# A change to a kernel

A Trainium2 kernel in raw Bass. Each change is traced through the code before it is run; then its result is given, and at the end why.

## The inputs

From the reference program:

~~~python
D_MODEL = 1024
BATCH = 1
SEQ = 256
DEPTH = 2
N_EVEN = (DEPTH + 1) // 2
N_ODD = DEPTH // 2
A_WIDTH = D_MODEL // 2
A_GROUP = 128
A_GROUPS = A_WIDTH // A_GROUP
A_CHUNK = 128
LN_EPS = 1e-5
B_WIDTH = D_MODEL // 2
B_HEAD = 64
B_HEADS = B_WIDTH // B_HEAD
LORA_W = 64
LORA_A = 64
LORA_G = 128
GN_EPS = 64e-5
SHIFT_W = 3 * B_WIDTH + LORA_W + LORA_A + LORA_G
EVEN_IN = 2 * A_WIDTH + SHIFT_W
C_HEAD = 64
C_HEADS = D_MODEL // C_HEAD
C_PATTERNS = ((128, 1), (512, 4), (2048, 16))
Q_BLOCK = 128
NEG_INF = -1e30
D_FF = 2816
CONV_WIDTH = 3
RMS_EPS = 1e-6
N_EVEN_2 = (DEPTH + 1) // 2
N_ODD_2 = DEPTH // 2
N_SUB = 3
FFN_RES = 0.5
D_FF_2 = ((8 * D_MODEL // 3 + 127) // 128) * 128
POOL_WINDOWS = (2, 4, 8, 16)
POOL_GROUPS = len(POOL_WINDOWS)
POOL_DIM = D_MODEL // 2
POOL_GROUP_DIM = POOL_DIM // POOL_GROUPS
D_SSM = D_MODEL
SSD_HEADDIM = 64
SSD_HEADS = D_SSM // SSD_HEADDIM
SSD_GROUPS = 2
D_STATE = 128
CONV_K = 4
CONV_DIM = D_SSM + 2 * SSD_GROUPS * D_STATE
def setup_inputs(seed=0):
    out = dict(first_inputs(seed))
    for name, value in second_inputs(seed + 1).items():
        if name != "x":
            out[name + "_2"] = value
    for name, value in third_inputs(seed + 2).items():
        if name != "x":
            out[name + "_3"] = value
    return out
def setup_inputs(seed=0):
    import zlib
    import numpy as np
    out = dict(_drawn_inputs(seed))
    spreads = {}
    factors = {'ev_ln_g': 5.213,
     'ev_ln_b': 4.75,
     'ev_b_s': 3.521,
     'ev_w2': 6.523,
     'ev_a0': 2.914,
     'ev_k_k': 8.0,
     'ev_k_a': 6.025,
     'ev_gn_g': 6.441,
     'ev_gn_b': 5.47,
     'od_norm': 8.0,
     'pool_scale_2': 5.388,
     'ssd_conv_b_2': 6.823,
     'ssd_d_2': 6.97,
     'ssd_norm_g_2': 3.486,
     'mla_q_norm_g_2': 8.0,
     'mla_kv_norm_g_2': 7.605,
     'gla_out_norm_3': 3.205,
     'conv_b_3': 4.033}
    for name, (base, spread) in spreads.items():
        noise = np.random.default_rng([zlib.crc32(name.encode()), seed]).standard_normal(out[name].shape)
        drawn = base * np.exp(spread * noise) if base else spread * noise
        out[name] = jnp.asarray(drawn.astype(out[name].dtype))
    for name, factor in factors.items():
        out[name] = (out[name] * factor).astype(out[name].dtype)
    return out
~~~

## The kernel

This version passes the check below. Parts that the changes do not touch are left out, as marked.

~~~python
from contextlib import ExitStack
import numpy as np
import concourse.bass as bass
from concourse import mybir
F32 = mybir.dt.float32
F32R = mybir.dt.float32r
I32 = mybir.dt.int32
ALU = mybir.AluOpType
ACT = mybir.ActivationFunctionType
P = 128
T = 256
NCH = T // P
D = 1024
KD = D // P
# ... lines 15 to 17 left out
UNIT = TILES * P
SLOTS = 3
HALF_E = float(np.exp(-0.5))
STREAM = [
# ... lines 22 to 27 left out
STAGES = ['ev', 'ffn0', 'dil', 'ffn1', 'ffn2', 'ssd', 'ffn3', 'ffn4', 'mla', 'ffn5', 'gla', 'ffn6', 'fin3']
# ... lines 29 to 50 left out
CONSTS = [("ident", 128), ("eps", 4), ("tri", 256), ("ones", 128), ("blk64", 128)]
# ... lines 52 to 59 left out
def shape_constants():
# ... lines 61 to 64 left out
    c[:, CCOL["ident"]:CCOL["ident"] + P] = np.eye(P)
    c[:, CCOL["ones"]:CCOL["ones"] + P] = 1
# ... lines 67 to 72 left out
    pair = lev[:, 0].T
    def diagonal(m):
        return np.concatenate([m[:64, ..., :64], m[64:, ..., 64:]], 0)
    out["ev"] = np.concatenate([diagonal(pair), diagonal(lev[:, 1:6]).reshape(P, -1), diagonal(lev[:, 0]), diagonal(np.eye(P))], 1)
    out["ev_mid"] = np.concatenate([s <= t, s < t], 1).astype(int) - (s <= 63)
    tt, kk = np.arange(T)[:, None], np.arange(T)[None, :]
# ... lines 79 to 114 left out
def three_blocks(nc, dram, out, counts):
    S = Steps(counts)
    stack = ExitStack()
    with stack:
        def sb(name, shape, dt=F32):
            return stack.enter_context(nc.sbuf_tensor(name, shape, dt))
        def sem(name):
            return stack.enter_context(nc.semaphore(name))
        ring = sb("ring", [P, SLOTS, UNIT])
        w_hi = sb("w_hi", [P, SLOTS, UNIT], F32R)
        w_lo = sb("w_lo", [P, SLOTS, UNIT], F32R)
# ... lines 126 to 143 left out
        with ExitStack() as over:
            zs = over.enter_context(nc.sbuf_tensor("zs", [P, 2, 2, T], F32))
            acc = over.enter_context(nc.sbuf_tensor("acc", [P, 2, 2, T], F32))
            sil = over.enter_context(nc.sbuf_tensor("sil", [P, 2, T], F32))
# ... lines 148 to 150 left out
        with ExitStack() as over:
            over.enter_context(nc.sbuf_tensor("below", [P, mixed_size - 8 * T], F32))
            e_hi = over.enter_context(nc.sbuf_tensor("e_hi", [P, 4, T], F32R))
            e_lo = over.enter_context(nc.sbuf_tensor("e_lo", [P, 4, T], F32R))
        with ExitStack() as over:
            p_hi = over.enter_context(nc.sbuf_tensor("p_hi", [P, KD, T], F32R))
            over.enter_context(nc.sbuf_tensor("below_a", [P, T], F32))
            a_hi = over.enter_context(nc.sbuf_tensor("a_hi", [P, 4, T], F32R))
            a_lo = over.enter_context(nc.sbuf_tensor("a_lo", [P, 4, T], F32R))
            over.enter_context(nc.sbuf_tensor("below_p", [P, 10752 - 17 * T], F32))
            p_lo = over.enter_context(nc.sbuf_tensor("p_lo", [P, KD, T], F32R))
        with ExitStack() as over:
            over.enter_context(nc.sbuf_tensor("below_o", [P, 9728], F32))
            o_hi = over.enter_context(nc.sbuf_tensor("o_hi", [P, KD, T], F32R))
            o_lo = over.enter_context(nc.sbuf_tensor("o_lo", [P, KD, T], F32R))
        with ExitStack() as over:
            over.enter_context(nc.sbuf_tensor("below_n", [P, 17408], F32))
# ... lines 168 to 170 left out
        h_hi = sb("h_hi", [P, KD, T], F32R)
        h_lo = sb("h_lo", [P, KD, T], F32R)
        ps = [stack.enter_context(nc.psum_tensor(f"ps{i}", [P, 512], F32)) for i in range(8)]
        w_full = [sem(f"w_full{i}") for i in range(SLOTS)]
        hi_ready, unit_done = sem("hi_ready"), sem("unit_done")
        lo_ready = [sem(f"lo_ready{i}") for i in range(SLOTS)]
        z_free = sem("z_free")
        taps_done, silu_done, g_done = sem("taps_done"), sem("silu_done"), sem("g_done")
# ... lines 179 to 185 left out
        def after(name):
            return steps[name.split(":")[0]], S.at(name)
# ... lines 188 to 208 left out
        ones, ident, blk64, tri = C("ones"), C("ident"), C("blk64"), C("tri", 256)
        eps_at = {e: const[:, CCOL["eps"] + j:CCOL["eps"] + j + 1] for e, j in EPS_COL.items()}
        order = [n for n, _, _ in STREAM]
        kind = {n: k for n, k, _ in STREAM}
# ... lines 213 to 216 left out
        for name in order:
            zbase[name] = n
            n += count[name] if kind[name] == "A" else 22 if name in conv_ffns else 0
        nconv = {"ffn0": 0, "ffn1": 1, "ffn6": 2}
        def hi(act, n, i=0):
            if not isinstance(i, int) or n < UNITS:
                act.wait_ge(w_full[n % SLOTS], 16 * (n // SLOTS + 1) + i * 16)
                if n >= SLOTS:
                    act.wait_ge(unit_done, n - SLOTS + 1 + i * 3)
                act.activation(w_hi[:, n % SLOTS], ring[:, n % SLOTS], ACT.Copy).then_inc(hi_ready, 1)
        def lo(dve, n, i=0):
            if not isinstance(i, int) or n < UNITS:
                dve.wait_ge(hi_ready, n + 1 + i * 3)
                dve.tensor_tensor(w_lo[:, n % SLOTS], ring[:, n % SLOTS], w_hi[:, n % SLOTS],
                                  ALU.subtract).then_inc(lo_ready[n % SLOTS], 1)
        def first_hi(act, half):
            cols = slice(half * UNIT // 2, (half + 1) * UNIT // 2)
            act.wait_ge(*((load_sem("w0"), 16) if half == 0 else (w_full[0], 16)))
            done = act.activation(w_hi[:, 0, cols], ring[:, 0, cols], ACT.Copy)
            done.then_inc(*(step("act:ev.whi") if half == 0 else (hi_ready, 1)))
        def first_lo(eng, half):
            cols = slice(half * UNIT // 2, (half + 1) * UNIT // 2)
            eng.wait_ge(*(after("act:ev.whi") if half == 0 else (hi_ready, 1)))
            done = eng.tensor_tensor(w_lo[:, 0, cols], ring[:, 0, cols], w_hi[:, 0, cols], ALU.subtract)
            done.then_inc(*(step("dve:ev.wlo") if half == 0 else (lo_ready[0], 1)))
        def unit_by_kind(pe, n):
            def block(kind, k):
                act, w = (h_lo if kind == "lo" else h_hi)[:, k], w_lo if kind == "w_lo" else w_hi
                for b in range(2):
                    c = (2 * k + b) * P
                    done = pe.matmul(ps[n][:, b * T:(b + 1) * T], w[:, n, c:c + P], act, start=kind == "hi" and b == 0 and k == 0,
                                     stop=kind == "w_lo" and b == 1 and k == KD - 1, skip_group_check=True)
# ... lines 249 to 251 left out
            for k in range(KD):
                if n == 0:
                    pe.wait_ge(*after(f"act:ev.hi{k}"))
                    if k % 4 == 0:
                        pe.wait_ge(*(after("act:ev.whi") if k == 0 else (hi_ready, 1)))
                block("hi", k)
            for k in range(KD):
                if n == 0 and k % 2 == 0:
                    pe.wait_ge(*after(f"dve:ev.lo{k // 2}"))
                block("lo", k)
            for k in range(KD):
                if k % 4 == 0 and (n == 0 or k == 0):
                    pe.wait_ge(*(after("dve:ev.wlo") if n == 0 and k == 0 else (lo_ready[n], 1)))
                done = block("w_lo", k)
            done.then_inc(unit_done, 1)
        def lo_half(dve, n, half):
            cols = slice(half * UNIT // 2, (half + 1) * UNIT // 2)
            if half == 0:
                dve.wait_ge(hi_ready, n + 1)
            done = dve.tensor_tensor(w_lo[:, n % SLOTS, cols], ring[:, n % SLOTS, cols], w_hi[:, n % SLOTS, cols],
                                     ALU.subtract)
            if half == 1:
                done.then_inc(lo_ready[n % SLOTS], 1)
        def product(pe, o, w, a_hi, a_lo, first, last, **kw):
# ... lines 276 to 281 stand in the diff
            if parts:
                for k in range(ks):
                    pe.wait_ge(*after(f"act:{parts}.hi{k}"))
                    for b in range(2):
                        c, o = (2 * k + b) * P, ps[bank][:, b * T:(b + 1) * T]
                        pe.matmul(o, w_hi[:, s, c:c + P], h_hi[:, k], start=b == 0 and k == 0, stop=False,
                                  skip_group_check=True)
                        pe.matmul(o, w_lo[:, s, c:c + P], h_hi[:, k], start=False, stop=False, skip_group_check=True)
                for k in range(ks):
                    if k % 2 == 0:
                        pe.wait_ge(*after(f"dve:{parts}.lo{k // 2}"))
                    for b in range(2):
                        c, o = (2 * k + b) * P, ps[bank][:, b * T:(b + 1) * T]
                        done = pe.matmul(o, w_hi[:, s, c:c + P], h_lo[:, k], start=False, stop=b == 1 and k == ks - 1,
                                         skip_group_check=True)
            for b in range(0 if parts else blocks):
                if b == 1 and mid:
                    mid()
                for k in range(ks):
                    c = (2 * k + b) * P
                    done = product(pe, ps[bank][:, b * T:(b + 1) * T], (w_hi[:, s, c:c + P], w_lo[:, s, c:c + P]),
                                   h_hi[:, k], h_lo[:, k], k == 0, k == ks - 1)
            done.then_inc(unit_done, 1)
        def a_unit_by_token(pe, n, bank):
            pe.wait_ge(lo_ready[n % SLOTS], n // SLOTS + 1)
            s = n % SLOTS
            for c in range(NCH):
                o = ps[bank][:, c * T:(c + 1) * T]
                for k in range(KD):
                    t = slice(c * P, (c + 1) * P)
                    wh, wl = w_hi[:, s, k * T:(k + 1) * T], w_lo[:, s, k * T:(k + 1) * T]
                    pe.matmul(o, h_hi[:, k, t], wh, start=k == 0, stop=False)
                    pe.matmul(o, h_lo[:, k, t], wh, start=False, stop=False)
                    done = pe.matmul(o, h_hi[:, k, t], wl, start=False, stop=k == KD - 1)
# ... lines 316 to 328 stand in the diff
                c = (8 * kk + b) * P
                done = product(pe, down_block(b, far, banks), (w_hi[:, s, c:c + P], w_lo[:, s, c:c + P]), a_hi(kk), a_lo(kk),
                               first and kk == 0 and (b % 2 == 0 or far and b == 7), last and kk == 1 and b % 2 == 1,
                               skip_group_check=True)
                if tag and kk == 1 and b in ((1, 3, 5, 6) if far else (1, 3, 5)):
                    done.then_inc(*step(f"pe:{tag}.b{b // 2}"))
            done.then_inc(unit_done, 1)
        def norm_act(act, tag, src, kb, size, eps, ready, shift=None, dst=0, split=True, between=None):
            norm_act_squares(act, tag, src, kb, eps, ready, dst)
            if between:
                between()
            norm_act_root(act, tag, size, eps)
# ... lines 341 to 362 left out
        def norm_act_parts(act, tag, kb, shift=None, dst=0):
            for k in range(kb):
# ... lines 365 to 367 left out
                src, dest = hf[:, dst + k], h_hi[:, dst + k]
                done = act.activation(dest, src, ACT.Copy) if shift is None else \
                    act.activation(dest, src, ACT.Identity, bias=shift(k))
                done.then_inc(*step(f"act:{tag}.hi{k}"))
# ... lines 372 to 376 left out
        def norm_pool(pool, tag):
            if tag in TWICE:
                return
            for q in range(3):
                pool.wait_ge(*after(f"act:{tag}.sq{q}"))
                pool.tensor_tensor(hf[:, 2 * q], hf[:, 2 * q], hf[:, 2 * q + 1],
                                   ALU.add).then_inc(*step(f"pool:{tag}.pair{q}"))
        def keep_warm(pe, n, bank=1, tag=None):
            for _ in range(n):
                if tag == "ev":
                    pe.matmul(ps[bank][:, 0:T], once[:, 0:P], once[:], start=True, stop=True)
                else:
                    pe.matmul(ps[bank][:, 0:T], ones, tri, start=True, stop=True)
        def token_sums(pe, sums, k, cols, weights, starts, last):
            for c in range(NCH):
                for e in range(2):
                    t = c * P + 64 * e
                    done = pe.matmul(sums[64 * e:64 * e + 64, cols(c)], hf[:, k, t:t + 64], weights, start=c < starts,
                                     stop=last and c == 1, skip_group_check=True)
            return done
        def norm_pe(pe, tag, kb, dst=0):
            if tag not in STAGES:
                norm_pe_sums(pe, tag, kb, dst)
                norm_pe_over(pe, tag)
                return
            sums, warm = ps[norm_banks(tag)[0]], 6 if tag in ("ffn1", "ffn5") else 1
            if tag in TWICE:
                norm_pe_twice(pe, tag, sums, warm)
                return
            for k, w in ((0, "pool:{}.pair0"), (2, "pool:{}.pair1"), (4, "pool:{}.pair2"), (6, "act:{}.sq3"), (7, "act:{}.sq4")):
                pe.wait_ge(*after(w.format(tag)))
                done = token_sums(pe, sums, k, lambda c: slice(c, c + 1), once[:, 0:1] if tag == "ev" else ones[:, 0:1],
                                  int(k == 0), k == 7)
            done.then_inc(*step(f"pe:{tag}.ss"))
            keep_warm(pe, 1, warm, tag)
# ... lines 412 to 418 stand in the diff
                pe.wait_ge(*after(f"act:{tag}.sq{q}"))
                for k in range(k0, k0 + n):
                    done = token_sums(pe, sums, k, lambda c: slice(2 * c, 2 * c + 2), twice_w[:, w, k], int(k == 0), k == KD - 1)
            done.then_inc(*step(f"pe:{tag}.ss"))
            keep_warm(pe, 1, warm)
            for j, (made, name, at) in enumerate((("rstd", "over", norm_banks(tag)[1]), ("rstd1", "over1", 2))):
                pe.wait_ge(*after(f"dve:{tag}.{made}"))
                for c in range(NCH):
                    done = pe.matmul(ps[at][:, c * P:(c + 1) * P],
                                     twice_rtok[:, 2 * j + c:2 * j + c + 1].broadcast_to([P, P]), ident,
                                     start=True, stop=True)
                done.then_inc(*step(f"pe:{tag}.{name}"))
            keep_warm(pe, 1, warm)
        def norm_pe_sums(pe, tag, kb, dst=0):
            sums = norm_banks(tag)[0]
            for k in range(kb):
                if k % 2 == 0:
                    pe.wait_ge(*after(f"act:{tag}.sq{k // 2}"))
                done = token_sums(pe, ps[sums], dst + k, lambda c: slice(c, c + 1), ones[:, 0:1], int(k == 0), k == kb - 1)
            done.then_inc(*step(f"pe:{tag}.ss"))
        def norm_pe_over(pe, tag):
            over = norm_banks(tag)[1]
            pe.wait_ge(*after(f"dve:{tag}.rstd"))
            for c in range(NCH):
                done = pe.matmul(ps[over][:, c * P:(c + 1) * P], rtok[:, c:c + 1].broadcast_to([P, P]), ident,
# ... lines 444 to 456 left out
        def twice_tables(dve):
            ones_at = twice_w[:].rearrange("p a k b -> p (a k) b")[:, :, 0]
            dve.tensor_copy(ones_at, ones[:, 0:2 * KD])
# ... lines 460 to 472 left out
        def norm_dve_parts(dve, tag, src, kb, gain, shift=None, dst=0, split=True, to=None):
# ... lines 474 to 479 left out
            for q in range(kb // 2 if split else 0):
                dve.wait_ge(*after(f"act:{tag}.hi{2 * q + 1}"))
                k = dst + 2 * q
                if shift is None:
                    done = dve.tensor_tensor(h_lo[:, k:k + 2], hf[:, k:k + 2], h_hi[:, k:k + 2], ALU.subtract)
                else:
                    for j in range(2):
                        done = dve.scalar_tensor_tensor(out=h_lo[:, k + j], in0=hf[:, k + j], scalar=shift(k + j),
                                                        in1=h_hi[:, k + j], op0=ALU.add, op1=ALU.subtract)
                done.then_inc(*step(f"dve:{tag}.lo{q}"))
        DOWN_BANKS = {"dil": (2, 3, 0, 1), "mla": (2, 3, 0, 1)}
        def residual_dve(dve, tag, last_unit, factor=None, between=None):
            if tag in TWICE:
                dve.wait_ge(*after(f"dve:{tag}.re7"))
# ... lines 494 to 500 stand in the diff
                    o = down_block(b, far, banks)
                    if factor is None and n == 1:
                        done = dve.tensor_tensor(x[:, b], o, x[:, b], ALU.add)
                    elif factor is not None:
                        done = dve.scalar_tensor_tensor(out=x[:, b], in0=o, scalar=factor(b), in1=x[:, b],
                                                        op0=ALU.mult, op1=ALU.add)
                if factor is None and n == 2:
                    done = dve.tensor_tensor(x[:, k:k + 2], ps[banks[q]][:].rearrange("p (a b) -> p a b", a=2),
                                             x[:, k:k + 2], ALU.add)
                done.then_inc(*step(f"dve:{tag}.res{q}"))
            if between is not None:
                lo_half(dve, between, 1)
        def b_stage_pe(pe, name, waits, tag, shift=0, begin=0):
            for l in range(begin, count[name]):
                if waits[l]:
                    pe.wait_ge(*after(waits[l]))
                far = 2 * l >= KD
                end = l == count[name] - 1
                b_unit(pe, BASE[name] + l, 0, lambda kk: e_hi[:, 2 * l + kk - KD] if far else h_hi[:, (2 * l + kk + shift) % KD],
                       lambda kk: e_lo[:, 2 * l + kk - KD] if far else h_lo[:, (2 * l + kk + shift) % KD],
                       l == 0, end, tag if end else None)
        def between_of(s):
            n = last_unit[s] + (1 if s.startswith("ffn") else 2)
            return n if n < UNITS else None
        def b_stage_act(act, name, owed=0):
            for l in range(count[name] - owed):
                hi(act, BASE[name] + l + SLOTS)
        def b_stage_dve(dve, name, owed=0):
            for l in range(count[name] - owed):
                lo(dve, BASE[name] + l + SLOTS)
        def groups(eng, name, first, number, body):
            b = BASE[name]
            peel = 3 if zbase[name] < 3 and first == 0 else 0
            for l in range(first, first + peel):
                body(b + l, 0)
            turns = (number - peel) // 3
            if turns > 1:
                with eng.Fori(0, turns, 1) as i:
                    for j in range(3):
                        body(b + first + peel + j, i)
                peel += 3 * turns
            for l in range(first + peel, first + number):
                body(b + l, 0)
        def a_stage_pe(pe, name, parts, ch, by_token=0, half_last=False, ks=KD, before={}):
            b = BASE[name]
            def one(n, i):
                if zbase[name] >= 3 or n - b >= 3:
                    pe.wait_ge(z_free, zbase[name] + n - b - 2 + i * 3)
                a_unit(pe, n, (n - b) % 3, i, ks=ks, parts=parts if n == b else None)
            groups(pe, name, 0, ch - half_last, one)
            if half_last:
                pe.wait_ge(z_free, zbase[name] + ch - 3)
                a_unit(pe, b + ch - 1, (ch - 1) % 3, 0, blocks=1, ks=ks)
# ... lines 554 to 558 left out
        def a_stage_act(act, name, off, ch, tok=None, by_token=0, half_last=False, behind={}):
            b = BASE[name]
            def one(n, i):
                act.wait_ge(unit_done, n + 1 + i * 3)
                act.activation(mix[:, bass.ds(off + (n - b) * 512 + i * 1536, 512)], ps[(n - b) % 3][:],
                               ACT.Copy).then_inc(z_free, 1)
                hi(act, n + SLOTS, i)
            groups(act, name, 0, ch - half_last, one)
            if half_last:
                n = b + ch - 1
                act.wait_ge(unit_done, n + 1)
                act.activation(mix[:, off + (ch - 1) * 512:off + (ch - 1) * 512 + T], ps[(n - b) % 3][:, 0:T],
                               ACT.Copy).then_inc(z_free, 1)
                hi(act, n + SLOTS)
            for l in range(ch, ch + by_token):
                act.wait_ge(unit_done, b + l + 1)
                act.activation(tok(l - ch), ps[l % 3][:].rearrange("p (c n) -> p c n", c=2),
                               ACT.Copy).then_inc(z_free, 1)
                hi(act, b + l + SLOTS)
                if l in behind:
                    behind[l]()
        def a_stage_dve(dve, name, ch=None, behind={}):
            groups(dve, name, 0, ch or count[name], lambda n, i: lo(dve, n + SLOTS, i))
            for l in range(ch or count[name], count[name]):
                lo(dve, BASE[name] + l + SLOTS)
# ... lines 584 to 593 left out
        def mod_dve(dve, name, j, turn, i):
            u, each = MOD_FIRST[name] + MOD_EACH[name] * turn + j, MOD_EACH[name]
            dve.wait_ge(m_full[j], 16 * (MOD_TURN[name][j] + turn + 1) + i * 16)
# ... lines 597 to 600 left out
            if j == each - 1:
# ... lines 602 to 605 left out
                dve.wait_ge(m_part, MOD_TURN[name][0] + turn + 1 + i)
        MOD_GAINS = {"ffn1": (0, (0,)), "ffn2": (0, (1, 2)), "ffn3": (1, (0,)), "ffn4": (1, (1, 2))}
        def mod_gains(dve, name):
            l, parts = MOD_GAINS[name]
            for q in parts:
# ... lines 611 to 624 left out
                up(4, b + 5, i), up(5, b + 6, i), down(1, b + 7, i)
            for j in range(turns + 2, 11):
                up(2 * j, b + 3 * j - 1, 0), up(2 * j + 1, b + 3 * j, 0), down(j - 1, b + 3 * j + 1, 0)
            down(10, b + 32, 0)
        gb_hot, gb_rel, gb_row = below[:, 0:384], mod[:, 0:8], below[:, 384:768]
        skew = nc.dram_tensor("bias_rows", (8, P, 384), F32, kind="Internal").ap()
        def ffn_pe(pe, name, parts):
            f = int(name[3:])
            conv = name in conv_ffns
            def up(m, n, i):
                if m >= 2:
                    if conv:
# ... lines 637 to 662 stand in the diff
                    if m < KF - 1:
                        hi(act, n + SLOTS, i)
# ... lines 665 to 671 stand in the diff
                dst = g_hi[:, m] if isinstance(i, int) else g_hi[:, m + 2 * i]
                act.activation(dst, gf[:, e], ACT.Copy).then_inc(ghi_done, 1)
                if m == KF - 1:
                    hi(act, n + SLOTS)
                if m == 1 and name in ("ffn0", "ffn3"):
                    act.wait_ge(load_sem("c"), 16 if name == "ffn0" else 32)
                    act.activation(m_cs, m_cs, ACT.Silu).then_inc(*step(f"act:{name}.c"))
            def down(j, n, i):
                if j < 10:
                    hi(act, n + SLOTS, i)
            ffn_order(act, name, up, down)
        def ffn_dve(dve, name):
            f = int(name[3:])
            conv = name in conv_ffns
            def up(m, n, i):
                e = m % 2
                if conv:
# ... lines 689 to 691 left out
                    for half in range(2):
                        dve.scalar_tensor_tensor(out=acc[:, e, half, 1:T], in0=zs[:, e, half, 0:T - 1],
                                                 scalar=vat("fcw" + name[3:], 44 + 22 * half + m + i * 2),
                                                 in1=acc[:, e, half, 1:T], op0=ALU.mult,
                                                 op1=ALU.add).then_inc(taps_done, 1)
                    for half in range(2):
                        dve.wait_ge(taps_done, k + half + 1 + i * 8)
                        dve.scalar_tensor_tensor(out=acc[:, e, half, 2:T], in0=zs[:, e, half, 0:T - 2],
                                                 scalar=vat("fcw" + name[3:], 22 * half + m + i * 2),
                                                 in1=acc[:, e, half, 2:T], op0=ALU.mult,
                                                 op1=ALU.add).then_inc(taps_done, 1)
                if m % 2 == 0:
                    lo(dve, n + SLOTS, i)
                dve.wait_ge(silu_done, 22 * f + m + 1 + i * 2)
                if 22 * f + m >= 2:
# ... lines 707 to 713 stand in the diff
                if name in dve_alone:
                    dve.wait_ge(ghi_done, 22 * f + m + 1 + i * 2)
                    dst, src = (g_lo[:, m], g_hi[:, m]) if isinstance(i, int) else (g_lo[:, m + 2 * i], g_hi[:, m + 2 * i])
                    dve.tensor_tensor(dst, gf[:, e], src, ALU.subtract).then_inc(glo_done, 1)
                if name in MOD_FIRST and m % 2 < MOD_EACH[name]:
                    if not isinstance(i, int):
                        mod_dve(dve, name, m % 2, 1, i)
                    elif m in (2, 3):
                        if m == 2 and name in ("ffn0", "ffn3"):
                            dve.wait_ge(*after(f"act:{name}.c"))
                        mod_dve(dve, name, m % 2, 0, 0)
            def down(j, n, i):
                if name in dve_alone and j < 9:
                    lo(dve, n + SLOTS, i)
# ... lines 728 to 734 left out
        def ffn_pool(pool, name):
# ... lines 736 to 740 left out
            def down(j, n, i):
                if j < 9:
                    lo(pool, n + SLOTS, i)
            ffn_order(pool, name, up, down)
        def ffn_pool_owed(pool, n):
            if n < UNITS:
                pool.wait_ge(lo_ready[(n - 1) % SLOTS], (n - 1) // SLOTS + 1)
                lo(pool, n)
# ... lines 749 to 780 left out
        halves = [slice(0, 64), slice(64, P)]
# ... lines 782 to 804 left out
        def ev_act_loads(act):
# ... lines 806 to 813 left out
            act.dma_start(gb_rel[32:33], dram["const"][0:1, CCOL["ones"]:CCOL["ones"] + 8]).then_inc(load_sem("rel"), 16)
# ... lines 815 to 842 left out
        def ev_pe_early(pe):
# ... lines 844 to 847 left out
            for l in range(2, EV_UNITS):
                if l == 3:
                    pe.wait_ge(z_free, zbase["ev_in"] + 2)
                    for k in range(4):
                        done = pe.matmul(ps[6][:, 0:T], ones, raw[:, k], start=k == 0, stop=k == 3)
                    done.then_inc(*step("pe:ev.mean"))
                if l == 5:
                    pe.wait_ge(*after("act:ev.sq"))
                    for k in range(4):
                        done = pe.matmul(ps[7][:, 0:T], ones, ev_sq[:, k], start=k == 0, stop=k == 3)
                    done.then_inc(*step("pe:ev.var"))
                if l == 6:
# ... lines 860 to 868 left out
                    for c in range(NCH):
                        done = pe.matmul(ps[3 + c][:], ones[0:1], ev_rows[0:1, 0], start=False, stop=True)
# ... lines 871 to 894 left out
                a_unit(pe, BASE["ev_in"] + l, l % 3, 0)
# ... lines 896 to 898 left out
            for c in range(NCH):
                for k in range(4):
                    done = pe.transpose(bank(3 + c, 4, P)[:, k], ev_xc[:, k, c * P:(c + 1) * P], ident)
            done.then_inc(*step("pe:ev.vT"))
        def ev_pe(pe):
# ... lines 904 to 911 left out
            for c in range(NCH):
                pe.matmul(ps[3 + c][:], ones[0:1], ev_rows[0:1, 1], start=True, stop=False, skip_group_check=True)
            for c in range(NCH):
                for g in range(4):
                    done = pe.matmul(bank(3 + c, 4, P)[:, g], ev_vtok[:, c, g * P:(g + 1) * P], ev_ws[:, g], start=False,
                                     stop=g == 3, skip_group_check=True)
# ... lines 918 to 928 left out
            for c in range(NCH):
                for b in range(4):
                    done = pe.transpose(bank(c, 4, P)[:, b], pm[:, 8 + b, c * P:(c + 1) * P], ident)
            done.then_inc(*step("pe:ev.v"))
            keep_warm(pe, 3, 5)
            pe.wait_ge(*after("dve:ev.ka"))
            pe.wait_ge(*after("dve:ev.bonus"))
            for j, src in enumerate((ev_be, ev_ka)):
                for b in range(4):
                    done = pe.transpose(bank((5, 2)[j], 4, P)[:, b], src[:, b, 0], ident)
# ... lines 939 to 958 left out
            for h in range(8):
                for e in range(2):
                    done = pe.matmul(ps[6][64 * e:64 * e + 64, 64 * h:64 * h + 64], ev_m4[0][:, h, 1, 64 * e:64 * e + 64],
                                     ev_v[:, 0, 64 * h:64 * h + 64], start=h == 0, stop=h == 7, skip_group_check=True)
            done.then_inc(*step("pe:ev.r0"))
            for h in range(0, 8, 2):
                for e in range(2):
                    pe.matmul(bank(7, 4, 64)[64 * e:64 * e + 64, h // 2], ev_m4[1][:, h, 1, 64 * e:64 * e + 64],
                              ev_v[:, 1, 64 * h:64 * h + 64], start=h == 0, stop=False, skip_group_check=True)
# ... lines 968 to 1021 left out
            for h in range(8):
                r = ev_rows_of(h)
                pe.matmul(bank(7, 4, P)[r, h // 2], ev_z[r, h // 2], ev_ar[r, h // 2, 1, 0], start=h < 2, stop=False,
                          skip_group_check=True)
# ... lines 1026 to 1067 left out
        def ev_pe_corrections(pe, c, at):
            for h in range(8):
                done = pe.matmul(bank(at, 4, P)[ev_rows_of(h), h // 2], ev_u[:, h], ev_m4[c][:, h, 2], start=False, stop=h > 5,
                                 skip_group_check=True)
            done.then_inc(*step(f"pe:ev.o{c}"))
        def ev_out_part(pe, l, first, end):
            n = BASE["ev_out"] + l
            s = n % SLOTS
            if first == 0:
                pe.wait_ge(lo_ready[s], n // SLOTS + 1)
# ... lines 1078 to 1081 left out
            if end == 16:
                done.then_inc(unit_done, 1)
# ... lines 1084 to 1112 left out
        def ev_act_early(act):
            raw, pm = ev_raw, ev_pm
            for l in range(EV_UNITS):
                n = BASE["ev_in"] + l
                act.wait_ge(unit_done, n + 1)
# ... lines 1118 to 1134 left out
                if l == 6:
                    act.wait_ge(*after("dve:ev.kk0"))
                    act.wait_ge(unit_done, BASE["ev_in"] + 1)
# ... lines 1138 to 1165 left out
        def ev_act(act):
# ... lines 1167 to 1180 left out
            act.activation(h_hi[:, 0:4], ev_ya, ACT.Copy).then_inc(*step("act:ev.yahi"))
# ... lines 1182 to 1271 left out
        def ev_dve(dve):
# ... lines 1273 to 1306 left out
            for l in range(6):
# ... lines 1308 to 1316 left out
                if l == 0:
                    dve.wait_ge(*after("act:ev.yahi"))
                    dve.tensor_tensor(h_lo[:, 0:4], ev_ya, h_hi[:, 0:4], ALU.subtract).then_inc(*step("dve:ev.yalo"))
# ... lines 1320 to 1428 left out
        def att_pe_step(pe, a, k):
            t, n = a["tag"], a["heads"] // 2
            if k < n:
                if k >= 1 + a["deep"]:
                    pe.wait_ge(*after(f"dve:{t}.max{k - 1 - a['deep']}"))
                pair = (2 * k, 2 * k + 1)
                terms = [a["terms"](h) for h in pair]
                last = len(terms[0]) - 1
# ... lines 1437 to 1444 left out
            if m >= 0:
                pe.wait_ge(*after(f"act:{t}.pt{m}"))
                if m % 2 == 0 and m >= 4:
                    pe.wait_ge(*after(f"dve:{t}.lo{m // 2 - 2}"))
# ... lines 1449 to 1468 left out
        def att_act_step(act, a, k):
# ... lines 1470 to 1488 left out
            if m >= 0 and m % 2 == 1:
                j = m // 2
                act.wait_ge(*after(f"pe:{t}.o{m}"))
                act.activation(a["to"][0][:, 2 * j:2 * j + 2], bank(6 + j % 2, 2, T), ACT.Copy).then_inc(*step(f"act:{t}.hi{j}"))
# ... lines 1493 to 1495 left out
        def att_dve_step(dve, a, k, between=None):
# ... lines 1497 to 1513 left out
            if 0 <= m < n:
                pair = slice(2 * m, 2 * m + 2)
                dve.wait_ge(*after(f"act:{t}.e{m}"))
                dve.reciprocal(a["st"][:, 3, pair], a["st"][:, 2, pair]).then_inc(*step(f"dve:{t}.r{m}"))
# ... lines 1518 to 1524 left out
            if m >= 0 and m % 2 == 1:
                j = m // 2
                dve.wait_ge(*after(f"act:{t}.hi{j}"))
                dve.tensor_tensor(a["to"][1][:, 2 * j:2 * j + 2], bank(6 + j % 2, 2, T), a["to"][0][:, 2 * j:2 * j + 2],
                                  ALU.subtract).then_inc(*step(f"dve:{t}.lo{j}"))
# ... lines 1530 to 1551 left out
        def dil_pe(pe):
# ... lines 1553 to 1570 left out
            for l in range(4):
                if l < 3:
                    att(12 + l)
                pe.wait_ge(*after(f"dve:dil.att.lo{l}"))
# ... lines 1575 to 1578 left out
        def dil_act(act):
            b = BASE["qkv"]
            act.dma_start(dl_bias, dram["c_dil"]).then_inc(load_sem("dil"), 16)
            for l, (what, j) in enumerate(DIL_ORDER):
                if l in DIL_STEP:
                    att_act_step(act, dil, DIL_STEP[l])
                act.wait_ge(unit_done, b + l + 1)
# ... lines 1586 to 1629 left out
        ML_KV, ML_V, ML_ROPE, ML_K, ML_R, ML_N = 0, 4, 5, 6, 7, 9
# ... lines 1631 to 1633 left out
        ML_MID = {10: 0, 11: 2, 12: 4}
        ml_kv_in, ml_q_in = ml_in[:, 0:2], ml_in[:, 2:8]
        def mla_pe(pe):
# ... lines 1637 to 1650 left out
            def values():
# ... lines 1652 to 1654 left out
                pe.wait_ge(lo_ready[n % SLOTS], n // SLOTS + 1)
# ... lines 1656 to 1665 left out
                done.then_inc(unit_done, 1)
            for l in range(13):
# ... lines 1668 to 1685 left out
                a_unit(pe, b + l, ML_BANK[l], blocks=1 if l == ML_ROPE else 2, ks=6 if l >= ML_R else KD,
                       parts="mla" if l == 0 else "mla.q" if l == ML_R else None,
                       mid=turned if l == ML_N else (lambda: att(ML_MID[l])) if l in ML_MID else None)
            for l in range(4):
# ... lines 1690 to 1694 left out
                pe.wait_ge(*after(f"dve:mla.att.lo{l}"))
                b_unit(pe, BASE["mla_o"] + l, 0, lambda kk: n_hi[:, 2 * l + kk], lambda kk: n_lo[:, 2 * l + kk], l == 0, l == 3,
                       "mla" if l == 3 else None, banks=DOWN_BANKS["mla"], mid=(lambda: att(ML_HEAD[16])) if l == 2 else None)
        def mla_act(act):
# ... lines 1699 to 1705 left out
            def halves():
                for k in range(2):
                    act.wait_ge(*after(f"dve:mla.kv.h{k}"))
                    act.activation(e_hi[:, k], hf[:, 6 + k], ACT.Copy).then_inc(*step(f"act:mla.kv.hi{k}"))
            for l in range(13):
# ... lines 1711 to 1723 left out
                act.wait_ge(unit_done, b + l + 1)
# ... lines 1725 to 1866 left out
        def ssd_pe(pe):
# ... lines 1868 to 1912 left out
            def warm(n):
# ... lines 1914 to 1916 left out
            def fill(n):
                for l, kk, b in queue[:n]:
                    u = BASE["ab_out"] + l
                    s, c = u % SLOTS, (8 * kk + b) * P
                    if kk == 0 and b == 0:
                        pe.wait_ge(lo_ready[s], u // SLOTS + 1)
# ... lines 1923 to 1926 left out
                    if kk == 1 and b == 7:
                        done.then_inc(unit_done, 1)
# ... lines 1929 to 1977 left out
            for c in range(NCH):
                pe.matmul(sums[:, 2 * c + 1:2 * c + 2], hf[:, 4, c * P:(c + 1) * P], ones[:, 0:1], start=False, stop=False,
                          skip_group_check=True)
# ... lines 1981 to 1996 left out
            for l in range(2, 6):
                pe.wait_ge(*after(f"dve:ssd.ylo{l - 2}"))
                far, end = l >= 4, l == 5
# ... lines 2000 to 2002 left out
        def ssd_act(act):
# ... lines 2004 to 2006 left out
            for l in range(count["ab_in"]):
# ... lines 2008 to 2015 left out
                act.wait_ge(unit_done, n + 1)
# ... lines 2017 to 2035 left out
                if 0 <= l - 3 < CONV_UNITS:
                    act.wait_ge(*after(f"dve:ssd.conv{l - 3}"))
                    k = conv_blocks(l - 3)[0][1]
                    act.activation(sd_cb[:, k:k + 2], sd_cb[:, k:k + 2], ACT.Silu).then_inc(*step(f"act:ssd.silu{l - 3}"))
# ... lines 2040 to 2083 left out
        def ssd_dve(dve):
# ... lines 2085 to 2089 left out
            for l in range(count["ab_in"]):
# ... lines 2091 to 2119 left out
                if 0 <= l - 1 < CONV_UNITS:
                    dve.wait_ge(*after(f"act:ssd.tap{l - 1}"))
                    for d in (1, 2, 3):
# ... lines 2123 to 2128 left out
                        done.then_inc(*step(f"dve:ssd.conv{l - 1}" if d == 3 else f"dve:ssd.tap{l - 1}{d}"))
# ... lines 2130 to 2212 left out
        def gla_pe(pe):
# ... lines 2214 to 2296 left out
            for l in range(2):
                pe.wait_ge(*after(f"dve:gla.att.lo{1 - l}"))
# ... lines 2299 to 2301 left out
        def gla_act(act):
# ... lines 2303 to 2336 left out
            def gate():
                act.wait_ge(z_free, zbase["gla_in"] + 13)
                act.activation(gl_r, gl_r, ACT.Silu).then_inc(*step("act:gla.silu"))
# ... lines 2340 to 2353 left out
            for l, (kind_, j) in enumerate(GL_ORDER):
# ... lines 2355 to 2358 left out
                act.wait_ge(unit_done, g + l + 1)
# ... lines 2360 to 2377 left out
        def gla_dve(dve):
# ... lines 2379 to 2437 left out
            for q in range(4):
                dve.wait_ge(*(after(f"pe:gla.a.b{q}") if q < 3 else (unit_done, BASE["br_gla"] + 4)))
# ... lines 2440 to 2442 left out
            def last_low(q):
                s, p = slice(2 * q, 2 * q + 2), (2 * q + 4) % KD
                dve.wait_ge(*after(f"act:gla.mhi{q}"))
                dve.tensor_tensor(h_lo[:, p:p + 2], gl_mixed[:, s], h_hi[:, p:p + 2], ALU.subtract).then_inc(*step(f"dve:gla.mlo{q}"))
            for q in range(4):
                s = slice(2 * q, 2 * q + 2)
                dve.wait_ge(*(after(f"pe:gla.b.b{q}") if q < 3 else (unit_done, BASE["br_moba"] + 2)))
# ... lines 2450 to 2460 left out
        with nc.Block() as block:
            @block.sync
            def _(sp):
# ... lines 2464 to 2467 left out
                sp.dma_start(const[:, 0:NFIRST], dram["const"][:, 0:NFIRST]).then_inc(load_sem("first"), 16)
# ... lines 2469 to 2475 left out
                def units(n, end):
                    turns = (end - n) // 3
                    if turns > 1:
                        with sp.Fori(0, turns, 1) as i:
                            for j in range(3):
                                sp.wait_ge(lo_ready[(n + j) % SLOTS], (n + j) // SLOTS + i)
# ... lines 2482 to 2485 left out
                    for m in range(n + 3 * turns, end):
                        sp.wait_ge(lo_ready[m % SLOTS], m // SLOTS)
                        sp.dma_start(ring[:, m % SLOTS], dram["weights"][m]).then_inc(w_full[m % SLOTS], 16)
                def mod_unit(name, j, turn=0, i=0):
                    each = MOD_EACH[name]
                    sp.dma_start(m_ring[:, j].rearrange("p b k -> p (b k)"),
                                 dram["modw"][MOD_FIRST[name] + each * turn + j + i * each]).then_inc(m_full[j], 16)
                at = SLOTS
                for s in MOD_FIRST:
# ... lines 2495 to 2506 left out
                    with sp.Fori(0, FFN_TURNS - 1, 1) as i:
                        for j in range(3):
                            n = b + 8 + j
                            sp.wait_ge(lo_ready[n % SLOTS], n // SLOTS + i)
# ... lines 2511 to 2516 left out
                last = STAGES[-1]
                for q in range(4):
                    sp.wait_ge(*after(f"dve:{last}.h{2 * q + 1}"))
# ... lines 2520 to 2533 left out
            def _(act):
# ... lines 2535 to 2537 left out
                for i, s in enumerate(STAGES):
                    norm_act(act, s, x, KD, D, 1e-6, source_ready(i), shift=norm_of[s][1],
                             split=not s.startswith("fin"), between=(lambda: act.wait_ge(load_sem("first"), 16)) if i == 0 else None)
# ... lines 2541 to 2613 left out
def lay_out(a):
    at = {}
    def ev_in():
        w = a["ev_w_in"][0]
        u, v, r, k, val, lora = (w[:, c:d] for c, d in ((0, 512), (512, 1024), (1024, 1536), (1536, 2048), (2048, 2560),
# ... lines 2619 to 2720 left out
~~~

## The check

Each version is built for the chip and then run in the instruction-level simulator with its race detector on. The run must end, and the outputs must be finite and agree with the reference within bounds. A version can fail by a data race, a semaphore race, a deadlock, NaN or inf, wrong values, a read of memory that it has not written, or a refusal by the build. The simulator fills memory that was never written with NaN and refuses most reads of bytes that still belong to an earlier tile.

## Change 1, to the kernel above

~~~diff
--- before.py
+++ after.py
@@ -276,6 +276,28 @@
             pe.matmul(o, w[0], a_hi, start=first, stop=False, **kw)
             pe.matmul(o, w[0], a_lo, start=False, stop=False, **kw)
             return pe.matmul(o, w[1], a_hi, start=False, stop=last, **kw)
+        def alternating_unit(pe, n, half, i=0, parts=None):
+            pe.wait_ge(lo_ready[n % SLOTS], n // SLOTS + 1 + i)
+            s = n % SLOTS
+            o = [ps[half + 6 * b][:, 0:T] for b in range(2)]
+            for k in range(KD):
+                cols = [slice((2 * k + b) * P, (2 * k + b + 1) * P) for b in range(2)]
+                if parts:
+                    pe.wait_ge(*after(f"act:{parts}.hi{k}"))
+                for b in range(2):
+                    pe.matmul(o[b], w_hi[:, s, cols[b]], h_hi[:, k], start=k == 0, stop=False, skip_group_check=True)
+                for b in range(0 if parts else 2):
+                    pe.matmul(o[b], w_hi[:, s, cols[b]], h_lo[:, k], start=False, stop=False, skip_group_check=True)
+                for b in range(2):
+                    done = pe.matmul(o[b], w_lo[:, s, cols[b]], h_hi[:, k], start=False, stop=k == KD - 1 and not parts,
+                                     skip_group_check=True)
+            for k in range(KD if parts else 0):
+                if k % 2 == 0:
+                    pe.wait_ge(*after(f"dve:{parts}.lo{k // 2}"))
+                for b in range(2):
+                    c = (2 * k + b) * P
+                    done = pe.matmul(o[b], w_hi[:, s, c:c + P], h_lo[:, k], start=False, stop=k == KD - 1, skip_group_check=True)
+            done.then_inc(unit_done, 1)
         def a_unit(pe, n, bank, i=0, blocks=2, ks=KD, parts=None, mid=None):
             pe.wait_ge(lo_ready[n % SLOTS], n // SLOTS + 1 + i)
             s = n % SLOTS
@@ -316,13 +338,25 @@
             done.then_inc(unit_done, 1)
         def down_block(b, far, banks=(2, 3, 4, 5)):
             return ps[6][:, 0:T] if far and b == 7 else ps[banks[b // 2]][:, (b % 2) * T:(b % 2 + 1) * T]
-        def b_unit(pe, n, i, a_hi, a_lo, first, last, tag=None, far=False, banks=(2, 3, 4, 5), mid=None):
+        def b_unit(pe, n, i, a_hi, a_lo, first, last, tag=None, far=False, banks=(2, 3, 4, 5), mid=None, alternate=False):
             pe.wait_ge(lo_ready[n % SLOTS], n // SLOTS + 1 + i)
             s = n % SLOTS
             tiles = [(kk, b) for kk in range(2) for b in range(8)]
             if tag:
                 tiles = [(kk, b) for q in range(3) for kk in range(2) for b in (2 * q, 2 * q + 1)]
                 tiles += [(0, 6), (1, 6), (0, 7), (1, 7)]
+            if alternate and not tag:
+                for kk in range(2):
+                    for pair in ((0, 2), (1, 3), (4, 6), (5, 7)):
+                        for kind in range(3):
+                            for b in pair:
+                                c = (8 * kk + b) * P
+                                done = pe.matmul(down_block(b, far, banks), (w_lo if kind == 2 else w_hi)[:, s, c:c + P],
+                                                 (a_lo if kind == 1 else a_hi)(kk),
+                                                 start=first and kk == 0 and kind == 0 and (b % 2 == 0 or far and b == 7), stop=False,
+                                                 skip_group_check=True)
+                done.then_inc(unit_done, 1)
+                return
             for kk, b in tiles:
                 if mid and (kk, b) == (1, 0):
                     mid()
@@ -412,7 +446,18 @@
             if tag == "ev":
                 pe.wait_ge(load_sem("first"), 16)
             norm_pe_over(pe, tag)
-            keep_warm(pe, 2, warm, tag)
+            if tag.startswith("fin"):
+                last_products(pe)
+            else:
+                keep_warm(pe, 2, warm, tag)
+        def last_products(pe):
+            for turn in range(2):
+                for j in range(9):
+                    pe.matmul(ps[1][:, 0:T], w_hi[:, 0, P * j:P * j + P], h_hi[:, j % 8], start=True, stop=True)
+                pe.matmul(ps[1][:, 0:P], ones, ident, start=True, stop=True)
+                for j in range(9):
+                    pe.matmul(ps[1 + j % 2][:, 0:T], w_hi[:, 0, P * j:P * j + P], h_hi[:, j % 8], start=True, stop=True)
+                pe.matmul(ps[1][:, 0:P], ones, ident, start=True, stop=True)
         def norm_pe_twice(pe, tag, sums, warm):
             w = list(TWICE).index(tag)
             for q, (k0, n) in enumerate(square_tiles(tag, KD)):
@@ -494,7 +539,7 @@
             for q, (k, n) in enumerate(square_tiles(tag, KD)):
                 if q == 1 and between is not None:
                     lo_half(dve, between, 0)
-                far = tag.startswith("ffn")
+                far = False
                 dve.wait_ge(*(after(f"pe:{tag}.b{q}") if q < 3 + far else (unit_done, last_unit + 1)))
                 banks = DOWN_BANKS.get(tag, (2, 3, 4, 5))
                 for b in range(k, k + n):
@@ -637,26 +682,28 @@
                         pe.wait_ge(z_free, zbase[name] + m - 1 + i * 2)
                     else:
                         pe.wait_ge(g_done, 22 * f + m - 1 + i * 2)
-                a_unit(pe, n, m % 2, i, parts=parts if m == 0 else None)
+                alternating_unit(pe, n, m % 2, i, parts=parts if m == 0 else None)
             def down(j, n, i):
                 pe.wait_ge(glo_done, 22 * f + 2 * j + 2 + i * 2)
                 b_unit(pe, n, i, lambda kk: g_hi[:, 2 * j + kk] if isinstance(i, int) else g_hi[:, 2 * j + kk + 2 * i],
                        lambda kk: g_lo[:, 2 * j + kk] if isinstance(i, int) else g_lo[:, 2 * j + kk + 2 * i],
-                       j == 0, j == 10, name if j == 10 else None, far=True)
+                       j == 0, j == 10, name if j == 10 else None, far=False, alternate=True)
             ffn_order(pe, name, up, down)
         def ffn_act(act, name):
             f = int(name[3:])
             conv = name in conv_ffns
             def up(m, n, i):
                 e = m % 2
+                made = [ps[e + 6 * b][:, 0:T] for b in range(2)]
                 act.wait_ge(unit_done, n + 1 + i * 3)
                 if conv:
                     c = nconv[name]
                     if 22 * c + m >= 2:
                         act.wait_ge(taps_done, 4 * (22 * c + m - 1) + i * 8)
-                    act.activation(zs[:, e], ps[e][:].rearrange("p (a b) -> p a b", a=2), ACT.Copy)
                     for half in range(2):
-                        done = act.activation(acc[:, e, half], ps[e][:, half * T:(half + 1) * T], ACT.Identity,
+                        act.activation(zs[:, e, half], made[half], ACT.Copy)
+                    for half in range(2):
+                        done = act.activation(acc[:, e, half], made[half], ACT.Identity,
                                               scale=vat("fcw" + name[3:], 88 + 22 * half + m + i * 2),
                                               bias=vat("fcb" + name[3:], 22 * half + m + i * 2))
                     done.then_inc(z_free, 1)
@@ -665,7 +712,7 @@
                     act.wait_ge(taps_done, 4 * (22 * c + m + 1) + i * 8)
                     act.activation(sil[:, e], acc[:, e, 0], ACT.Silu).then_inc(silu_done, 1)
                 else:
-                    act.activation(sil[:, e], ps[e][:, 0:T], ACT.Silu).then_inc(silu_done, 1)
+                    act.activation(sil[:, e], made[0], ACT.Silu).then_inc(silu_done, 1)
                     if m < KF - 1:
                         hi(act, n + SLOTS, i)
                 act.wait_ge(g_done, 22 * f + m + 1 + i * 2)
@@ -707,7 +754,7 @@
                     dve.wait_ge(glo_done, 22 * f + m - 1 + i * 2)
                 if conv:
                     dve.wait_ge(taps_done, k + 4 + i * 8)
-                val = acc[:, e, 1] if conv else ps[e][:, T:2 * T]
+                val = acc[:, e, 1] if conv else ps[6 + e][:, 0:T]
                 dve.tensor_tensor(gf[:, e], val, sil[:, e], ALU.mult).then_inc(g_done, 1)
                 if m % 2 == 1 and m < KF - 1:
                     lo(dve, n + SLOTS, i)
~~~

### Trace

1. The diff in order.
   - New `alternating_unit`: writes `ps[half]` and `ps[half + 6]`, columns 0:T; reads `w_hi`, `w_lo`, `h_hi`, `h_lo`; increments `unit_done`.
   - `b_unit`: new `alternate` path over block pairs (0,2), (1,3), (4,6), (5,7).
   - `norm_pe`: for `fin` tags, `last_products` replaces two warm matmuls and writes banks 1 and 2.
   - `residual_dve`: `far = False`, which touches its waits and the place of block 7.
   - `ffn_pe`: up uses `alternating_unit`, down uses `far=False, alternate=True`.
   - `ffn_act`: reads `made = [ps[e], ps[e + 6]]`.
   - `ffn_dve`: value read moves to `ps[6 + e][:, 0:T]`.

2. Does the new up unit cover the same products? For b=0 and b=1 the weight columns are `(2k+b)*128`, as in `a_unit`. With k=0, b=0 reads columns 0:128 and b=1 reads 128:256; with k=7 they are 1792:1920 and 1920:2048, the end of the slot. The terms are w_hi·h_hi, w_hi·h_lo and w_lo·h_hi. With `parts`, the h_lo term moves to a second loop over all eight k behind `dve:{parts}.lo0` to `lo3`. Each term appears once per block.

3. Are the PSUM bits right? Per bank there is one `start=True`, the w_hi·h_hi matmul at k=0. The two blocks lie in separate banks, 0 and 6 or 1 and 7, so neither clears the other's bits. The Trainium skill (PSUM) states that a first matmul clears the whole bank over its quadrants, and later ones add where bits are set. Columns 0:T are overwritten, then accumulated. This count is clean.

4. Who releases the banks inside a stage? m=0 uses 0/6, m=1 uses 1/7, m=2 returns to 0/6. Without conv, m=2 waits `g_done >= 22f+1`, the product of m=0. DVE's product reads `ps[6]` and needs `silu_done`, which ACT raises after reading `ps[0]`. Both banks are therefore drained. In the loop, `i*2` tracks the same parity. The last, m=21, waits for g of m=19, also banks 1/7.

5. For conv, m=2 waits `z_free >= zbase+1`. ACT first copies both `made` halves to `zs`, then writes both `acc` halves, and only the last activation increments `z_free`. ACT is strict FIFO, and its increment fires on completion of the last instruction, which reads `ps[e + 6]`. The earlier reads were issued before it on the same queue. DVE reads only `acc` and `zs` here. The number of `z_free` increments per m is unchanged at one.

6. Does splitting the `zs` copy disturb taps? `taps_done` is waited before the first write to the slot and again before the silu. DVE starts its taps behind left-out waits, but the final `acc` increment still follows both zs copies. The contents are identical: half 0 from b=0, half 1 from b=1.

7. Bank 6 formerly held down block 7. Is it still used there? Down now passes `far=False`, so block 7 is `ps[5][:, T:2T]`; blocks 0 to 7 fill banks 2 to 5. Up takes 0, 1, 6, 7. The sets are disjoint.

8. The alternate down order at j=0: b=0 and b=2 start banks 2 and 3 with kind 0, then kinds 1 and 2. Next b=1 and b=3 have `start` false, since b is odd; their bits were cleared, so the first write overwrites and later ones add. The same holds for 4/6 then 5/7 in banks 4 and 5: b=4 starts bank 4, b=6 starts bank 5, before b=5 and b=7. No start follows inside a bank already in use, and kk=1 has none. A middle j has `first` false. j=10 carries a tag, takes the old loop and gives every block both kk terms. Its `unit_done` increments once, as on the new path.

9. The residual. The tagged unit now steps `b0`, `b1`, `b2` only. DVE waits for these at q<3, and for `unit_done` at q=3 and later. A missing `b3` step is thus not waited for in the printed lines. If the tiles are (0,2), (2,2), (4,2), (6,1), (7,1), as the `sq3` and `sq4` waits suggest, block 6 waits for the whole unit, so DVE does not read bank 5 while PE writes block 7 there. Block 7 is read with `far` false from `ps[5]`, where PE put it. At q=0 DVE reads bank 2 while PE is in bank 3 or beyond.

10. Can the first up unit meet a norm reader in bank 6 or 7? m=0 writes bank 6 as soon as `hi0` is done, while DVE still scales later tiles from `norm_banks(tag)[1]`. That function is left out. For ffn1 and ffn5 the warm matmuls write bank 6 just after the over matmuls, so the over bank is not 6 there. If it is 7, m=1 reaches it only after m=0 has waited for `hi0` to `hi7`, each behind its h tile. For the other ffn tags the old code does not exclude 6, nor a late `re` read of bank 7 in a TWICE stage. The printed lines do not decide this; it remains the open risk.

11. Across stages, the older readers of banks 6 and 7, such as `dve:dil.att.lo`, feed the down projection, whose residual feeds the squares, `ss`, `rstd` and `hi`. The first up unit waits for `hi`, so those reads are finished.

12. `last_products` runs after `norm_pe_over`, so every square and residual of the final stage is complete and down banks 2 to 5 are drained. It reads `w_hi[:, 0]` up to column 1152 of 2048, written by an earlier unit, and `h_hi[:, 0..7]`, filled for ffn6. For `fin`, `split` is false. Both operands are F32R, output is 256 fp32 columns in one bank, and the second form is F32 with 128 columns. Nothing printed reads banks 1 or 2 afterwards; a left-out over bank of 2 would matter, but the TWICE path puts `over1` in 2 beside `over`, so that bank is not `over` there.

13. Weighing: arithmetic, start flags, bank release and residual placement all agree on both sides of the change. The riskiest new access is m=0's write to bank 6 during the norm; the ffn1 and ffn5 warm bank and the `hi{k}` waits cover it only in part, and the rest depends on left-out bank numbers. The forecast is a pass, with a PSUM race as the main alternative.

Verdict before the run: it passes the check (chance of passing: 70 in 100).

### Result

The version passed the check. It also gave the right result on a Trainium2 chip.

## Why change 1 passed

A near version failed with a data race:

~~~text
PsumBankConflict: PSUM bank conflict (core 0): Activation READ(ps0) and the earlier PE WRITE(ps0) both use PSUM bank 0, partitions 0-31, and nothing orders them: the earlier instruction is PE instruction #1732 and engine Activation is only synchronized with PE instructions through #1713.
Prior Instruction I-2556 :  PE Matmult out=[dt.float32@ps0_set+256:[[512, 128], [1, 256]]] in=[dt.float32r@h_hi_set+768:[[2048, 128], [1, 256]], dt.float32r@w_hi_set+2816:[[6144, 128], [1, 128]]] start_tensor_calc=False stop_tensor_calc=False tile_size=(128, 128) tile_position=(0, 0) 
[cut]
~~~

From that version to this one (the hunks that bear on the fault; 3 others are left out):

~~~diff
--- before.py
+++ after.py
@@ -280,5 +280,5 @@
             pe.wait_ge(lo_ready[n % SLOTS], n // SLOTS + 1 + i)
             s = n % SLOTS
-            o = [ps[b][:, half * T:(half + 1) * T] for b in range(2)]
+            o = [ps[half + 6 * b][:, 0:T] for b in range(2)]
             for k in range(KD):
                 cols = [slice((2 * k + b) * P, (2 * k + b + 1) * P) for b in range(2)]
@@ -540,5 +540,5 @@
                 if q == 1 and between is not None:
                     lo_half(dve, between, 0)
-                far = tag.startswith("ffn")
+                far = False
                 dve.wait_ge(*(after(f"pe:{tag}.b{q}") if q < 3 + far else (unit_done, last_unit + 1)))
                 banks = DOWN_BANKS.get(tag, (2, 3, 4, 5))
@@ -688,5 +688,5 @@
                 b_unit(pe, n, i, lambda kk: g_hi[:, 2 * j + kk] if isinstance(i, int) else g_hi[:, 2 * j + kk + 2 * i],
                        lambda kk: g_lo[:, 2 * j + kk] if isinstance(i, int) else g_lo[:, 2 * j + kk + 2 * i],
-                       j == 0, j == 10, name if j == 10 else None, far=True)
+                       j == 0, j == 10, name if j == 10 else None, far=False, alternate=True)
             ffn_order(pe, name, up, down)
         def ffn_act(act, name):
@@ -695,5 +695,5 @@
             def up(m, n, i):
                 e = m % 2
-                made = [ps[b][:, e * T:(e + 1) * T] for b in range(2)]
+                made = [ps[e + 6 * b][:, 0:T] for b in range(2)]
                 act.wait_ge(unit_done, n + 1 + i * 3)
                 if conv:
@@ -755,5 +755,5 @@
                 if conv:
                     dve.wait_ge(taps_done, k + 4 + i * 8)
-                val = acc[:, e, 1] if conv else ps[1][:, e * T:(e + 1) * T]
+                val = acc[:, e, 1] if conv else ps[6 + e][:, 0:T]
                 dve.tensor_tensor(gf[:, e], val, sil[:, e], ALU.mult).then_inc(g_done, 1)
                 if m % 2 == 1 and m < KF - 1:
~~~

The place most easily broken is two neighbouring up units. `up(0)` and `up(1)` take no bank wait on PE, and later ones wait only for unit m-2. PE therefore fills unit m+1 while ACT reads unit m after `unit_done`.

The near version put both parities in banks 0 and 1, differing only by column half. Its message names a PE write at `ps0_set+256`, half 1, with `h_hi_set+768` (k=3) and `w_hi_set+2816` (slot 1, column 768, b=0). With 6 matmuls per k, that is the 19th of an unparted unit: 1713+19=1732. This fits unit m+1 overtaking ACT's read of the unit ending at #1713, likely m=0 and m=1.

Here `o = [ps[half + 6 * b][:, 0:T] for b in range(2)]` gives even units banks 0 and 6 and odd units 1 and 7. `made` and `val` follow. The down call's `far=False` keeps block 7 in bank 5, and the residual's `far = False` reads it there, so bank 6 is free of down sums.

The deciding rule comes from the PSUM skill page and the message: two engines may not access one bank × quadrant at the same time, even at disjoint columns. The same bank pair returns only after the `z_free` or `g_done` wait for unit m-2.

The trace in hindsight. The forecast was right. Steps 4 and 5 decided it: banks 0/6 and 1/7 alternate, and reuse waits for unit m-2. Step 7 added that down sums use banks 2 to 5. The trace never asked what ACT reads while PE fills the next unit, the hazard the near run hit, and named the norm overlap as riskiest instead. Step 9's tile shapes were a guess. Steps 10 to 12 leaned on left-out norm banks and stage bodies. The pass settles the step 10 doubt for the simulator; the chip run shows a right result there.

To carry over. When matmul outputs are re-placed in PSUM, list the banks of the unit being written beside those another engine is still reading from the previous unit; separate column halves of one bank do not separate them.
